# A change to a kernel

A Trainium2 kernel in Tile for eight cores. Each change is traced through the code before it is run; then its result is given, and at the end why.

## The inputs

From the reference program:

~~~python
D_MODEL = 2048
BATCH = 1
SEQ = 1024
DEPTH = 2
CHUNK = 64
Q_BLOCK = 128
N_A_LAYERS = DEPTH // 2
N_B_LAYERS = DEPTH - N_A_LAYERS
MLA_HEADS = 16
MLA_NOPE = 128
MLA_ROPE = 64
MLA_V = 128
Q_RANK = 512
KV_RANK = 512
MLA_WIDTH = MLA_HEADS * MLA_V
MLA_IN = Q_RANK + KV_RANK + MLA_ROPE + MLA_WIDTH
ROPE_THETA = 10000.0
SW_HEADS = 32
SW_KV_HEADS = 4
SW_HEAD_DIM = 64
SW_WIDTH = SW_HEADS * SW_HEAD_DIM
WINDOW = 128
WIN_CHUNKS = WINDOW // CHUNK
ALIBI_MAX_EXP = 8.0
EPS = 1e-6
NEG = -1e30
kernel_name = "yoco_mla_swa_sink_hybrid"
_drawn_inputs = setup_float32
def setup_float32(seed: int = 0) -> dict:
    key = jax.random.key(0)
    ks = jax.random.split(key, 24)
    f32 = jnp.float32
    def w(k, shape, fan_in):
        return jax.random.normal(k, shape, f32) * (fan_in ** -0.5)
    def gain(k, shape):
        return 1.0 + 0.02 * jax.random.normal(k, shape, f32)
    nA, nB = N_A_LAYERS, N_B_LAYERS
    return {
        "x": jax.random.normal(ks[0], (BATCH, SEQ, D_MODEL), f32),
        "a_norm_g": gain(ks[1], (nA, D_MODEL)),
        "a_w_in": w(ks[2], (nA, D_MODEL, MLA_IN), D_MODEL),
        "a_q_norm_g": gain(ks[3], (nA, Q_RANK)),
        "a_w_uq": w(ks[4], (nA, Q_RANK, MLA_HEADS * (MLA_NOPE + MLA_ROPE)), Q_RANK),
        "a_kv_norm_g": gain(ks[5], (nA, KV_RANK)),
        "a_w_ukv": w(ks[6], (nA, KV_RANK, MLA_HEADS * (MLA_NOPE + MLA_V)), KV_RANK),
        "a_qn_g": gain(ks[7], (nA, MLA_NOPE)),
        "a_qr_g": gain(ks[8], (nA, MLA_ROPE)),
        "a_kn_g": gain(ks[9], (nA, MLA_NOPE)),
        "a_kr_g": gain(ks[10], (nA, MLA_ROPE)),
        "a_w_o": w(ks[11], (nA, MLA_WIDTH, D_MODEL), MLA_WIDTH),
        "kv_norm_g": gain(ks[12], (D_MODEL,)),
        "w_kv": w(ks[13], (D_MODEL, 2 * SW_KV_HEADS * SW_HEAD_DIM), D_MODEL),
        "k_norm_g": gain(ks[14], (SW_HEAD_DIM,)),
        "b_norm_g": gain(ks[15], (nB, D_MODEL)),
        "b_w_in": w(ks[16], (nB, D_MODEL, 2 * SW_WIDTH), D_MODEL),
        "b_q_norm_g": gain(ks[17], (nB, SW_HEAD_DIM)),
        "b_sinks": 0.5 * jax.random.normal(ks[18], (nB, SW_HEADS), f32),
        "b_w_o": w(ks[19], (nB, SW_WIDTH, D_MODEL), SW_WIDTH),
    }
def setup_float32(seed=0):
    import zlib
    import numpy as np
    out = dict(_drawn_inputs(seed))
    spreads = {}
    factors = {'a_norm_g': 8.0,
     'a_q_norm_g': 8.0,
     'a_kv_norm_g': 8.0,
     'a_qn_g': 8.0,
     'a_qr_g': 8.0,
     'a_kn_g': 8.0,
     'a_kr_g': 8.0,
     'kv_norm_g': 8.0,
     'k_norm_g': 8.0,
     'b_norm_g': 8.0,
     'b_q_norm_g': 8.0,
     'b_sinks': 5.718}
    for name, (base, spread) in spreads.items():
        noise = np.random.default_rng([zlib.crc32(name.encode()), seed]).standard_normal(out[name].shape)
        drawn = base * np.exp(spread * noise) if base else spread * noise
        out[name] = __import__('jax').numpy.asarray(drawn.astype(out[name].dtype))
    for name, factor in factors.items():
        out[name] = (out[name] * factor).astype(out[name].dtype)
    return out
def setup_inputs():
    return {k: jnp.asarray(v).astype(jnp.bfloat16) for k, v in setup_float32(0).items()}
~~~

## The kernel

This version passes the check below. Parts that the changes do not touch are left out, as marked.

~~~python
import numpy as np
import concourse.bass as bass
import concourse.tile as tile
from concourse import mybir
ALL8 = ("core_a", "core_b", "hbm")
GROUPS = [list(range(8))]
F32 = mybir.dt.float32
F16 = mybir.dt.float16
BF16 = mybir.dt.bfloat16
AF = mybir.ActivationFunctionType
ALU = mybir.AluOpType
AX = mybir.AxisListType
EPS = 1e-6
NT = 8
def input_shard_spec():
    return {
        "x": (None, ALL8, None),
        "a_w_uq": (None, None, ALL8),
        "a_w_ukv": (None, None, ALL8),
    }
def _tables():
    pos = np.arange(1024, dtype=np.float32)
# ... lines 23 to 30 left out
    for p in range(128):
        for c in range(128):
            if p < 64:
                dist[:, p, c] = abs(p - c) if c < 64 else abs(p - (c - 64) + 64)
            else:
                dist[:, p, c] = abs(p - c)
    dist[0, :64, 64:] = 1e30
    slopes = np.float32(2.0) ** (-8.0 * np.arange(1, 33, dtype=np.float32) / np.float32(32))
    nsl = np.broadcast_to(-slopes.reshape(8, 1, 4), (8, 128, 4)).copy()
    m1 = np.zeros((128, 128), np.float32)
    m2 = np.zeros((128, 128), np.float32)
# ... lines 42 to 44 left out
def kernel(tc, ins, outs):
# ... lines 46 to 48 left out
    cs_all, cs_tok, dist_np, nsl_np, m1_np, m2_np = _tables()
    d_csall = nc.inline_tensor(cs_all.reshape(128, 1024), name="d_csall")
    d_cstok = nc.inline_tensor(cs_tok.reshape(1024, 128), name="d_cstok")
    d_dist = nc.inline_tensor(np.ascontiguousarray(dist_np.transpose(1, 0, 2)).reshape(128, 256), name="d_dist")
# ... lines 53 to 55 left out
    x = ins["x"][0]
    w_in = ins["a_w_in"][0]
    w_uq = ins["a_w_uq"][0]
    w_ukv = ins["a_w_ukv"][0]
    w_o = ins["a_w_o"][0]
# ... lines 61 to 67 left out
    with st:
        wpool = st.enter_context(tc.sbuf_pool(name="wp", bufs=10))
        cp = st.enter_context(tc.sbuf_pool(name="cp", bufs=1))
        sa = st.enter_context(ExitStack())
        A = sa.enter_context(tc.sbuf_pool(name="A", bufs=1))
        ps_mm = st.enter_context(tc.psum_pool(name="ps_mm", bufs=2))
        ps_tr = st.enter_context(tc.psum_pool(name="ps_tr", bufs=2))
        PEONLY = {mybir.EngineType.PE}
        PAD = {mybir.EngineType.PE, mybir.EngineType.Activation, mybir.EngineType.DVE}
        def hold(load, after):
            if after is not None:
                tc.add_manual_dep(
                    load.ins, after.ins.name, mybir.DependencyInfo(mybir.DependencyClass.Sync, mybir.DependencyReason.DATA), reason="after the send"
                )
        def wload(srcs, after=None):
            tiles = []
            for hf in range(2):
                t = wpool.tile([128, 8, 512], BF16, name="w", tag="w")
                for q in range(2):
                    r0 = hf * 1024 + q * 512
                    c = 0
                    for src, col0, ncol in srcs:
                        ld = nc.sync.dma_start(
                            out=t[:, q * 4 : q * 4 + 4, c : c + ncol],
                            in_=src[r0 : r0 + 512, slice(col0, col0 + ncol) if isinstance(col0, int) else bass.ds(col0, ncol)].rearrange("(k p) n -> p k n", p=128),
                        )
                        hold(ld, after)
                        c += ncol
                tiles.append(t)
            return tiles
        def wat(tiles, dt=BF16):
            return lambda kt: (tiles[kt // 8][:] if dt is BF16 else tiles[kt // 8][:].bitcast(dt))[:, kt % 8, :]
        gst = A.tile([16, 128], BF16, name="gst")
        nc.sync.dma_start(out=gst[:], in_=ins["a_norm_g"][0].rearrange("(k p) -> k p", p=128))
        xb = cp.tile([128, 2048], BF16, name="xb")
        nc.sync.dma_start(out=xb[:], in_=x[:, :])
        idbf = cp.tile([128, 384], BF16, name="idbf")
        nc.scalar.dma_start(out=idbf[:], in_=d_idbf[:, :])
        ident_bf, m1, m2 = idbf[:, 0:128], idbf[:, 128:256], idbf[:, 256:384]
        w_ckv = wat(wload([(w_in, 512, 512)]))
        w_kr_t = A.tile([128, 16, 64], BF16, name="w_kr_t")
        nc.sync.dma_start(out=w_kr_t[:], in_=w_in[:, 1024:1088].rearrange("(k p) n -> p k n", p=128))
        pid_sp = nc.sync.partition_id()
        id16 = cp.tile([128, 128], F16, name="id16")
        nc.sync.dma_start(out=id16[:], in_=d_id16[:, :])
        cs_my = A.tile([128, 128], F32, name="cs_my")
        nc.sync.dma_start(out=cs_my[:], in_=d_cstok[bass.ds(pid_sp * 128, 128), :])
        w_cq = wat(wload([(w_in, 0, 512)]))
        gst2 = A.tile([32, 128], BF16, name="gst2")
        def bcast(src, n, name, pool=A):
            t = pool.tile([128, n], BF16, name=name)
            nc.gpsimd.dma_start(out=t[:], in_=src[:].partition_broadcast(128))
            return t
# ... lines 121 to 130 left out
        w_ukv_t = A.tile([128, 4, 512], BF16, name="w_ukv_t")
        nc.sync.dma_start(out=w_ukv_t[:], in_=w_ukv.rearrange("(k p) n -> p k n", p=128))
        w_uq_t = A.tile([128, 4, 384], BF16, name="w_uq_t")
        cs_t = A.tile([128, 8, 128], F32, name="cs_t")
        eps = cp.tile([128, 1], F32, name="eps")
        nc.vector.memset(eps[:], EPS)
        one = cp.tile([128, 1], F32, name="one")
        nc.vector.memset(one[:], 1.0)
        gqk = A.tile([128, 128], F32, name="gqk")
        gqr = A.tile([128, 64], F32, name="gqr")
        gbk = cp.tile([128, 2, 64], F32, name="gbk")
        scale = 192 ** -0.5
        def rsqrt(pool, stat, n, inv_n, name):
            r = pool.tile([128, n], F32, name=name)
            nc.scalar.activation(out=r[:], in_=stat, func=AF.Ln, bias=eps[:], scale=inv_n)
            nc.scalar.activation(out=r[:], in_=r[:], func=AF.Exp, scale=-0.5)
            return r
        gT = cp.tile([128, 48], F32, name="gT")
        def gains():
            gp2 = ps_tr.tile([128, 64], BF16, name="gp2", tag="tr")
            nc.tensor.transpose(out=gp2[:, 0:32], in_=gst2[:, :], identity=ident_bf[0:32, 0:32])
            nc.vector.tensor_copy(out=gT[:, 16:48], in_=gp2[:, 0:32])
            nc.vector.scalar_tensor_tensor(out=gqk[:], in0=g_qn[:], scalar=scale, in1=g_kn[:], op0=ALU.mult, op1=ALU.mult)
            nc.vector.tensor_scalar_mul(out=gqr[:], in0=g_qr[:], scalar1=scale)
            for d in range(2):
                nc.vector.scalar_tensor_tensor(out=gbk[:, d, :], in0=g_bk[:], scalar=0.125, in1=g_bq[:], op0=ALU.mult, op1=ALU.mult)
        o_rcv = cp.tile([128, 8, 256], F16, name="o_rcv")
        sgT = cp.tile([128, 16, 128], F16, name="sgT")
        ssx = cp.tile([128, 1], F32, name="ssx")
        kv_all = cp.tile([128, 8, 1152], F16, name="kv_all")
        def silu(pool, psum, n, dst, fs=None):
            gm = pool.tile([128, n], F32, name="gm")
            if fs is None:
                nc.vector.tensor_scalar_max(out=gm[:], in0=psum, scalar1=-40.0)
            else:
                nc.vector.tensor_scalar(out=gm[:], in0=psum, scalar1=fs, scalar2=-40.0, op0=ALU.mult, op1=ALU.max)
            e = pool.tile([128, n], F32, name="ge", bufs=1)
            nc.scalar.activation(out=e[:], in_=gm[:], func=AF.Exp, scale=-1.0)
            nc.scalar.activation(out=e[:], in_=e[:], func=AF.Ln, bias=one[:], scale=1.0)
            nc.scalar.activation(out=e[:], in_=e[:], func=AF.Exp, scale=-1.0)
            nc.gpsimd.tensor_tensor(out=dst, in0=gm[:], in1=e[:], op=ALU.mult)
        q_all = cp.tile([128, 8, 1024], F16, name="q_all")
        cc = st.enter_context(
            tc.collective(replica_groups=GROUPS, shared_outs=[kv_all[:], q_all[:], o_rcv[:]], sems=12)
        )
        with tc.sbuf_pool(name="A2", bufs=2) as A2, tc.psum_pool(name="psS", bufs=2) as psS:
            kv_my = A.tile([128, 1152], F16, name="kv_my")
            q_my = A.tile([128, 1024], F16, name="q_my")
            hT = [A.tile([128, 16, 128], F16, name="hTh"), A.tile([128, 16, 128], F16, name="hTl", tag="lv")]
            junk = A.tile([128, 512], BF16, name="junk")
            ssx4 = A.tile([128, 4], F32, name="ssx4")
            jv = A.tile([128, 512], BF16, name="jv")
            def latent_mm(p, w, n, k0, k1, passes=2):
                for kt in range(k0, k1):
                    for v in range(passes):
                        nc.tensor.matmul(p[:, 0:n], hT[v][:, kt, :], w(kt), start=(kt == 0 and v == 0), stop=(kt == 15 and v == passes - 1))
            def cnorm(p, g, name):
                s = A.tile([128, 1], F32, name="s_" + name)
                nc.scalar.activation(out=junk[:, 0:512], in_=p[:, 0:512], func=AF.Square, accum_out=s[:])
                r = rsqrt(A, s[:], 1, 1.0 / 512, "r_" + name)
                cg = A.tile([128, 512], F32, name="cg_" + name, tag="cg")
                hl = A.tile([128, 2, 512], F16, name="hl_" + name)
                for b in range(2):
                    sl = slice(b * 256, b * 256 + 256)
                    nc.vector.scalar_tensor_tensor(out=cg[:, sl], in0=p[:, sl], scalar=r[:], in1=g[:, sl], op0=ALU.mult, op1=ALU.mult)
                for b in range(2):
                    sl = slice(b * 256, b * 256 + 256)
                    nc.scalar.copy(out=hl[:, 0, sl], in_=cg[:, sl])
                for b in range(2):
                    sl = slice(b * 256, b * 256 + 256)
                    nc.vector.tensor_tensor(out=hl[:, 1, sl], in0=cg[:, sl], in1=hl[:, 0, sl], op=ALU.subtract)
                return hl
            def ctrans(hl, dst):
                pt = ps_tr.tile([128, 1024], F16, name="ptc", tag="tr")
                for v in range(2):
                    for k in range(4):
                        c = (v * 4 + k) * 128
                        nc.tensor.transpose(out=pt[:, c : c + 128], in_=hl[:, v, k * 128 : k * 128 + 128], identity=id16[:])
                nc.scalar.copy(out=dst[:, 0:512], in_=pt[:, 0:512])
                nc.vector.tensor_copy(out=dst[:, 512:1024], in_=pt[:, 512:1024])
            def kr_norm(pkr):
                s = A.tile([128, 1], F32, name="s_kr")
                nc.scalar.activation(out=junk[:, 0:64], in_=pkr[:, 0:64], func=AF.Square, accum_out=s[:])
                r = rsqrt(A, s[:], 1, 1.0 / 64, "r_kr")
                krt = A.tile([128, 64], F32, name="krt")
                nc.vector.scalar_tensor_tensor(out=krt[:], in0=pkr[:, 0:64], scalar=r[:], in1=g_kr[:], op0=ALU.mult, op1=ALU.mult)
                kra = A.tile([128, 64], F32, name="kra")
                krb = A.tile([128, 64], F32, name="krb")
                nc.vector.tensor_mul(out=kra[:], in0=krt[:], in1=cs_my[:, 0:64])
                nc.vector.tensor_mul(out=krb[:, 0:32], in0=krt[:, 32:64], in1=cs_my[:, 64:96])
                nc.vector.tensor_mul(out=krb[:, 32:64], in0=krt[:, 0:32], in1=cs_my[:, 96:128])
                nc.vector.tensor_add(out=kra[:], in0=kra[:], in1=krb[:])
                krh = A.tile([128, 128], F16, name="krh")
                nc.vector.tensor_copy(out=krh[:, 0:64], in_=kra[:])
                nc.vector.tensor_sub(out=krh[:, 64:128], in0=kra[:], in1=krh[:, 0:64])
                return krh
            def h_group(k4):
                pt = ps_tr.tile([128, 4, 128], F32, name="pt", tag="tr")
                for j in range(4):
                    kt = k4 * 4 + j
                    nc.tensor.matmul(pt[:, j, :], xb[:, kt * 128 : kt * 128 + 128], dg[:, 0:128], start=True, stop=False)
                    nc.tensor.matmul(pt[:, j, :], xb[:, kt * 128 : kt * 128 + 128], dg[:, 128:256], start=False, stop=True)
                for j in range(4):
                    kt = k4 * 4 + j
                    nc.scalar.activation(out=hT[0][:, kt, :], in_=pt[:, j, :], func=AF.Copy, scale=gT[:, kt : kt + 1])
                for j in range(4):
                    kt = k4 * 4 + j
                    nc.vector.scalar_tensor_tensor(
                        out=hT[1][:, kt, :], in0=pt[:, j, :], scalar=gT[:, kt : kt + 1], in1=hT[0][:, kt, :], op0=ALU.mult, op1=ALU.subtract
                    )
            wkr = lambda kt: w_kr_t[:, kt, :]
            with tc.manual_schedule(engines=PAD):
                for b in range(2):
                    nc.scalar.activation(out=junk[:], in_=xb[:, b * 512 : b * 512 + 512], func=AF.Square, accum_out=ssx4[:, b : b + 1])
                gps = ps_tr.tile([128, 64], BF16, name="gps", tag="tr")
                nc.tensor.transpose(out=gps[:, 0:16], in_=gst[:, :], identity=ident_bf[0:16, 0:16])
                for b in range(2, 4):
                    sl = slice(b * 512, b * 512 + 512)
# ... lines 249 to 252 left out
                rhi = A.tile([128, 1], BF16, name="rhi")
                nc.vector.tensor_copy(out=rhi[:], in_=rx[:])
                rlo = A.tile([128, 1], F32, name="rlo")
                dg = A.tile([128, 256], BF16, name="dg")
# ... lines 257 to 259 left out
                pkv = ps_mm.tile([128, 512], F32, name="pmm", tag="mm")
                pkr = ps_mm.tile([128, 512], F32, name="pmm", tag="mm")
                h_group(0)
                h_group(1)
                latent_mm(pkv, w_ckv, 512, 0, 4)
                h_group(2)
                latent_mm(pkv, w_ckv, 512, 4, 8)
                h_group(3)
                latent_mm(pkv, w_ckv, 512, 8, 16)
                hl = cnorm(pkv, g_ckv, "kv")
                latent_mm(pkr, wkr, 64, 0, 16)
                krh = kr_norm(pkr)
                pcq = ps_mm.tile([128, 512], F32, name="pmm", tag="mm")
                latent_mm(pcq, w_cq, 512, 0, 4)
                ctrans(hl, kv_my)
                latent_mm(pcq, w_cq, 512, 4, 6)
                ptk = ps_tr.tile([128, 128], F16, name="ptk", tag="tr")
                nc.tensor.transpose(out=ptk[:], in_=krh[:], identity=id16[:])
                nc.vector.tensor_copy(out=kv_my[:, 1024:1152], in_=ptk[:])
                latent_mm(pcq, w_cq, 512, 6, 16)
                hlq = cnorm(pcq, g_cq, "q")
            inc = cc.remote_dma_broadcast_einops(kv_all[:], kv_my[:], remote_sem=cc.sems[0], repeat="R p f -> S p R f")
            cc.wait_inc(cc.sems[0], inc, acquire=[kv_all[:]])
            kv_trig = cc.last_trigger
            gates, sgb, pgs = {}, {}, {}
            def gate_load(b, after):
                gates[b] = wat(wload([(w_in, 1088 + b * 512, 512)], after))
            def gate(b):
                p = ps_mm.tile([128, 512], F32, name="pmm", tag="mm")
                c = (b % 2) * 256
                for kt in range(16):
                    nc.tensor.matmul(p[:, 0:256], hT[0][:, kt, :], gates[b // 2](kt)[:, c : c + 256], start=(kt == 0), stop=(kt == 15))
                pgs[b] = p
            def gate_act(b):
                sg = A2.tile([128, 256], F16, name="sg")
                silu(A2, pgs.pop(b)[:, 0:256], 256, sg[:])
                sgb[b] = sg
            def gate_tr(b):
                pt = ps_tr.tile([128, 2, 128], F16, name="ptg", tag="tr")
                for j in range(2):
                    nc.tensor.transpose(out=pt[:, j, :], in_=sgb[b][:, j * 128 : j * 128 + 128], identity=id16[:])
                nc.scalar.copy(out=sgT[:, b * 2 : b * 2 + 2, :], in_=pt[:])
            gate_load(0, None)
            hold(nc.sync.dma_start(out=w_uq_t[:], in_=w_uq.rearrange("(k p) n -> p k n", p=128)), kv_trig)
            hold(nc.sync.dma_start(out=cs_t[:], in_=d_csall[:, :].rearrange("p (t n) -> p t n", t=8)), kv_trig)
            KT = A.tile([128, 4, 1024], F16, name="KT")
            V = A.tile([128, 8, 256], F16, name="V", tag="lv")
            o_snd = A.tile([128, 8, 256], F16, name="o_snd")
            R, QTs, Ss, Os, PTs = {}, {}, {}, {}, {}
            PK, PQ, KS = {}, {}, {}
            def projK(t):
                pk = ps_mm.tile([128, 512], F32, name="pmm", tag="mm")
                for v in range(2):
                    for k in range(4):
                        nc.tensor.matmul(
                            pk[:, 0:256],
                            kv_all[:, t, (v * 4 + k) * 128 : (v * 4 + k + 1) * 128],
                            w_ukv_t[:, k, :].rearrange("p (h c) -> p h c", h=2)[:, :, 0:128],
                            start=(v + k == 0), stop=(v == 1 and k == 3),
                        )
                for k in range(4):
                    nc.tensor.matmul(
                        pk[:, 256:512],
                        kv_all[:, t, k * 128 : (k + 1) * 128],
                        w_ukv_t[:, k, :].rearrange("p (h c) -> p h c", h=2)[:, :, 128:256],
                        start=(k == 0), stop=(k == 3),
                    )
                PK[t] = pk
            def projQ(t):
                pq = ps_mm.tile([128, 512], F32, name="pmm", tag="mm")
                for v in range(2):
                    for k in range(4):
                        nc.tensor.matmul(
                            pq[:, 0:384],
                            q_all[:, t, (v * 4 + k) * 128 : (v * 4 + k + 1) * 128],
                            w_uq_t[:, k, :],
                            start=(v + k == 0), stop=(v == 1 and k == 3),
                        )
                PQ[t] = pq
            def normK_act(t):
                pk = PK[t]
                sk = A2.tile([128, 2], F32, name="sk")
                for h in range(2):
                    nc.scalar.activation(out=junk[:, 0:128], in_=pk[:, h * 128 : h * 128 + 128], func=AF.Square, accum_out=sk[:, h : h + 1])
                rk = rsqrt(A2, sk[:], 2, 1.0 / 128, "rk")
                ks = A2.tile([128, 4, 128], F16, name="ks")
                for h in range(2):
                    nc.scalar.activation(out=ks[:, h, :], in_=pk[:, h * 128 : h * 128 + 128], func=AF.Copy, scale=rk[:, h : h + 1])
                KS[t] = (ks, rk)
            def normK_dve(t):
                pk = PK.pop(t)
                ks, rk = KS[t]
                for h in range(2):
                    nc.vector.scalar_tensor_tensor(
                        out=ks[:, 2 + h, :], in0=pk[:, h * 128 : h * 128 + 128], scalar=rk[:, h : h + 1], in1=ks[:, h, :], op0=ALU.mult, op1=ALU.subtract
                    )
                nc.vector.tensor_copy(out=V[:, t, :], in_=pk[:, 256:512])
            def normK(t):
                normK_act(t)
                normK_dve(t)
            def normQ(t):
                pq = PQ.pop(t)
                sq = A2.tile([128, 4], F32, name="sqs")
                for h in range(2):
                    nc.scalar.activation(out=junk[:, 0:128], in_=pq[:, h * 192 : h * 192 + 128], func=AF.Square, accum_out=sq[:, h : 1 + h])
                    nc.scalar.activation(
                        out=junk[:, 0:64], in_=pq[:, h * 192 + 128 : h * 192 + 192], func=AF.Square, scale=2.0 ** 0.5, accum_out=sq[:, 2 + h : 3 + h]
                    )
                rq = rsqrt(A2, sq[:], 4, 1.0 / 128, "rq")
                qs = A2.tile([128, 2, 128], F16, name="qs")
                qr = A2.tile([128, 2, 64], F32, name="qr")
                for h in range(2):
                    nc.vector.scalar_tensor_tensor(
                        out=qr[:, h, :], in0=pq[:, h * 192 + 128 : h * 192 + 192], scalar=rq[:, 2 + h : 3 + h], in1=gqr[:], op0=ALU.mult, op1=ALU.mult
                    )
                for h in range(2):
                    nc.vector.scalar_tensor_tensor(
                        out=qs[:, h, :], in0=pq[:, h * 192 : h * 192 + 128], scalar=rq[:, h : 1 + h], in1=gqk[:], op0=ALU.mult, op1=ALU.mult
                    )
                qa = A2.tile([128, 2, 64], F32, name="qa")
                qb = A2.tile([128, 2, 64], F32, name="qb")
                cb = lambda lo, hi: cs_t[:, t, lo:hi].unsqueeze(1).to_broadcast([128, 2, hi - lo])
                nc.gpsimd.tensor_tensor(out=qb[:, :, 0:32], in0=qr[:, :, 32:64], in1=cb(64, 96), op=ALU.mult)
                nc.gpsimd.tensor_tensor(out=qb[:, :, 32:64], in0=qr[:, :, 0:32], in1=cb(96, 128), op=ALU.mult)
                nc.gpsimd.tensor_tensor(out=qa[:], in0=qr[:], in1=cb(0, 64), op=ALU.mult)
                qrd = A2.tile([128, 2, 2, 64], F16, name="qrd")
                for d in range(2):
                    nc.gpsimd.tensor_tensor(out=qrd[:, :, d, :], in0=qa[:], in1=qb[:], op=ALU.add)
                R[t] = (qs, qrd)
            def trans(t):
                ks, _ = KS.pop(t)
                qs, qrd = R.pop(t)
                pt = ps_tr.tile([128, 1024], F16, name="ptq", tag="tr")
                for j in range(4):
                    nc.tensor.transpose(out=pt[:, j * 128 : j * 128 + 128], in_=ks[:, j, :], identity=id16[:])
                for h in range(2):
                    nc.tensor.transpose(out=pt[:, 512 + h * 128 : 640 + h * 128], in_=qs[:, h, :], identity=id16[:])
                for h in range(2):
                    nc.tensor.transpose(out=pt[:, 768 + h * 128 : 896 + h * 128], in_=qrd[:, h, :, :].rearrange("p a b -> p (a b)"), identity=id16[:])
                nc.vector.tensor_copy(out=KT[:, :, t * 128 : t * 128 + 128], in_=pt[:, 0:512].rearrange("p (a b) -> p a b", a=4))
                QT = A2.tile([128, 4, 128], F16, name="QT")
                nc.scalar.copy(out=QT[:].rearrange("p a b -> p (a b)"), in_=pt[:, 512:1024])
                QTs[t] = QT
            def scores(t, h):
                QT = QTs[t]
                nk = (t + 1) * 128
                S = psS.tile([128, 1024], F32, name="S", tag="S%d" % h, bufs=1)
                for k0 in range(0, nk, 512):
                    k1 = min(nk, k0 + 512)
                    last = k1 == nk
                    nc.tensor.matmul(S[:, k0:k1], QT[:, h, :], KT[:, h, k0:k1], start=True, stop=False)
                    nc.tensor.matmul(S[:, k0:k1], QT[:, h, :], KT[:, 2 + h, k0:k1], start=False, stop=False)
                    nc.tensor.matmul(S[:, k0:k1], QT[:, 2 + h, :], kv_all[:, k0 // 128 : k1 // 128, 1024:1152], start=False, stop=not last)
                    if last:
                        nc.tensor.matmul(S[:, nk - 128 : nk], m1, m2, start=False, stop=True)
                nm = A2.tile([128, 1], F32, name="nm%d" % h)
                nc.vector.tensor_reduce(out=nm[:], in_=S[:, 0:nk], axis=AX.X, op=ALU.max, negate=True)
                Ss[t, h] = (S, nm)
            def smax(t, h):
                S, nm = Ss[t, h]
                nk = (t + 1) * 128
                P = A2.tile([128, 1024], F16, name="P%d" % h, bufs=1)
                l = A2.tile([128, 1], F32, name="l%d" % h)
                nc.scalar.activation(out=P[:, 0:nk], in_=S[:, 0:nk], func=AF.Exp, bias=nm[:], accum_out=l[:])
                Ss[t, h] = (S, P, l)
            def ptrans(t, h):
                S, P, l = Ss[t, h]
                nk = (t + 1) * 128
                pt = ps_tr.tile([128, 1024], F16, name="ptp", tag="tr")
                for j in range(t + 1):
                    nc.tensor.transpose(out=pt[:, j * 128 : j * 128 + 128], in_=P[:, j * 128 : j * 128 + 128], identity=id16[:])
                PT = A2.tile([128, 1024], F16, name="PT%d" % h, bufs=1)
                nc.vector.tensor_copy(out=PT[:, 0:nk], in_=pt[:, 0:nk])
                rl = A2.tile([128, 1], F32, name="rl%d" % h)
                nc.vector.reciprocal(out=rl[:], in_=l[:])
                PTs[t, h] = (PT, rl)
            def pv(t, h):
                S, P, l = Ss.pop((t, h))
                PT, rl = PTs.pop((t, h))
                po = S[:, 0:128]
                for j in range(t + 1):
                    nc.tensor.matmul(po, PT[:, j * 128 : j * 128 + 128], V[:, j, h * 128 : h * 128 + 128], start=(j == 0), stop=(j == t))
                if h == 0:
                    Os[t] = A2.tile([128, 256], F16, name="ob")
                nc.scalar.activation(out=Os[t][:, h * 128 : h * 128 + 128], in_=po, func=AF.Copy, scale=rl[:])
            def otr(t):
                o = Os.pop(t)
                pt = ps_tr.tile([128, 256], F16, name="pto", tag="tr")
                for h in range(2):
                    nc.tensor.transpose(out=pt[:, h * 128 : h * 128 + 128], in_=o[:, h * 128 : h * 128 + 128], identity=id16[:])
                nc.vector.tensor_copy(out=o_snd[:, t, :], in_=pt[:])
            with tc.manual_schedule(engines=PAD):
                gains()
                gate(0)
                ctrans(hlq, q_my)
                inc = cc.remote_dma_broadcast_einops(q_all[:], q_my[:], remote_sem=cc.sems[1], repeat="R p f -> S p R f")
                cc.wait_inc(cc.sems[1], inc, acquire=[q_all[:]])
                q_trig = cc.last_trigger
                gate_load(1, q_trig)
                gate_load(2, q_trig)
                gate_load(3, q_trig)
                gate_act(0)
                gate(1)
                gate_act(1)
                projK(0)
                normK(0)
                gate_tr(0)
                projK(1)
                normK(1)
                gate_tr(1)
                projQ(0)
                normQ(0)
                projQ(1)
                normQ(1)
                projK(2)
                trans(0)
                normK(2)
                scores(0, 0)
                scores(0, 1)
                smax(0, 0)
                smax(0, 1)
                projQ(2)
                trans(1)
                normQ(2)
                for t in range(NT):
                    nx = t + 1 < NT
                    pr = t + 3 < NT
                    ptrans(t, 0)
                    if pr:
                        projK(t + 3)
                    else:
                        gate(t)
                    pv(t, 0)
                    if t + 2 < NT:
                        trans(t + 2)
                    if pr:
                        normK_act(t + 3)
                    if nx:
                        scores(t + 1, 0)
                    ptrans(t, 1)
                    if pr:
                        normK_dve(t + 3)
                    else:
                        gate_act(t)
                    if nx:
                        smax(t + 1, 0)
                    if pr:
                        projQ(t + 3)
                    pv(t, 1)
                    if pr:
                        normQ(t + 3)
                    if 2 <= t <= 4:
                        gate(t)
                        gate_act(t)
                    if t >= 3:
                        gate_tr(t - 1)
                    if nx:
                        scores(t + 1, 1)
                        smax(t + 1, 1)
                    otr(t)
                gate_tr(7)
            inc = cc.remote_dma_broadcast_einops(o_rcv[:], o_snd[:], remote_sem=cc.sems[2], rearrange="R p S f -> S p R f")
            cc.wait_inc(cc.sems[2], inc, acquire=[o_rcv[:]])
        sa.close()
        with tc.sbuf_pool(name="B", bufs=1) as B, tc.sbuf_pool(name="B2", bufs=2) as B2, tc.psum_pool(name="psB", bufs=1) as psB:
            wo = [wat(wload([(w_o, b * 512, 512)])) for b in range(4)]
            dist = B.tile([128, 2, 128], F32, name="dist")
            nc.sync.dma_start(out=dist[:], in_=d_dist[:, :].rearrange("p (a b) -> p a b", a=2))
            nsl = B.tile([128, 4], F32, name="nsl")
            nc.sync.dma_start(out=nsl[:], in_=d_nsl[bass.ds(pid_sp * 128, 128), :])
            sinks = B.tile([128, 4], BF16, name="sinks")
            nc.sync.dma_start(out=sinks[:], in_=ins["b_sinks"][0, bass.ds(pid_sp * 4, 4)].partition_broadcast(128))
            t_bin = wload([(b_in, pid_sp * 256, 256), (b_in, pid_sp * 256 + 2048, 256)])
            wkv = B.tile([128, 16, 128], BF16, name="wkv")
            kvh = pid_sp // 2
            for d in range(2):
                nc.sync.dma_start(
                    out=wkv[:, :, d * 64 : d * 64 + 64],
                    in_=w_kv[:, bass.ds(kvh * 64 + d * 256, 64)].rearrange("(k p) n -> p k n", p=128),
                )
            w_in2 = wat(t_bin, F16)
            w_bin = wat(t_bin)
            wkv16 = wkv[:].bitcast(F16)
            for kt in range(16):
                nc.vector.tensor_scalar_mul(out=w_in2(kt), in0=w_bin(kt), scalar1=gT[:, 32 + kt : 33 + kt])
                nc.vector.tensor_scalar_mul(out=wkv16[:, kt, :], in0=wkv[:, kt, :], scalar1=gT[:, 16 + kt : 17 + kt])
            ogT = B.tile([128, 16, 128], F16, name="ogT")
            for c in range(4):
# ... lines 548 to 551 left out
            x1 = B.tile([128, 2048], F32, name="x1")
            ss = B.tile([128, 4], F32, name="ss4")
            jk = B.tile([128, 512], BF16, name="jk")
            s0 = B.tile([128, 1], F32, name="s0")
            is0 = B.tile([128, 1], F32, name="is0")
            snd3 = B.tile([128, 514], F16, name="snd3")
            pieces = [q_all[:, :, 0:512], q_all[:, :, 512:1024], kv_all[:, :, 0:512], kv_all[:, :, 512:1026]]
            xss = {}
            def wo_mm(b):
                sl = slice(b * 512, b * 512 + 512)
                p = ps_mm.tile([128, 512], F32, name="pmm", tag="mm")
                for kt in range(16):
                    nc.tensor.matmul(p[:], ogT[:, kt, :], wo[b](kt), start=(kt == 0), stop=(kt == 15))
                nc.vector.tensor_add(out=x1[:, sl], in0=p[:], in1=xb[:, sl])
                nc.scalar.activation(out=jk[:], in_=x1[:, sl], func=AF.Square, accum_out=ss[:, b : b + 1])
                if b == 0:
                    t0 = B.tile([128, 1], F32, name="t0")
# ... lines 569 to 572 left out
                xs = B2.tile([128, 512], F16, name="xs")
                nc.vector.tensor_scalar_mul(out=xs[:], in0=x1[:, sl], scalar1=s0[:])
                xss[b] = xs
            def wo_tr(b):
                xs = xss.pop(b)
                pt = ps_tr.tile([128, 512], F16, name="ptx", tag="tr")
                for j in range(4):
                    nc.tensor.transpose(out=pt[:, j * 128 : j * 128 + 128], in_=xs[:, j * 128 : j * 128 + 128], identity=id16[:])
                if b < 3:
                    snd = B.tile([128, 512], F16, name="snd%d" % b)
                    nc.vector.tensor_copy(out=snd[:], in_=pt[:])
                else:
                    snd = snd3
                    s1 = B.tile([128, 1], F32, name="s1")
                    nc.vector.tensor_reduce(out=s1[:], in_=ss[:], axis=AX.X, op=ALU.add)
                    r1 = rsqrt(B, s1[:], 1, 1.0 / 2048, "r1")
                    f1 = B.tile([128, 1], F32, name="f1")
# ... lines 590 to 594 left out
                cc.wait_inc(cc.sems[3 + b], inc, acquire=[pieces[b]])
            def h2(kt, t):
                src = (q_all, kv_all)[kt // 8]
                return src[:, t, (kt % 8) * 128 : (kt % 8) * 128 + 128]
            fT = B.tile([128, 8], F32, name="fT")
            efT = B.tile([128, 8], F32, name="efT")
            KA = B.tile([128, 8, 128], F16, name="KA")
            KB = B.tile([128, 8, 128], F16, name="KB")
            Va = B.tile([128, 8, 64], F16, name="Va")
            Vb = B.tile([128, 8, 64], F16, name="Vb")
            nc.gpsimd.memset(KA[:, 0, 64:128], 0.0)
            nc.gpsimd.memset(Va[64:128, 0, :], 0.0)
            o2_snd = B.tile([128, 8, 256], F16, name="o2_snd")
            PQ, PG, QN, QT2, SB, PT2, OG, SG = {}, {}, {}, {}, {}, {}, {}, {}
            def f_prep():
                nc.vector.tensor_add(out=fT[:], in0=kv_all[:, :, 1024], in1=kv_all[:, :, 1025])
                rf = B.tile([128, 8], F32, name="rf")
                nc.vector.reciprocal(out=rf[:], in_=fT[:])
                nc.vector.scalar_tensor_tensor(out=efT[:], in0=rf[:], scalar=EPS, in1=rf[:], op0=ALU.mult, op1=ALU.mult)
            def qkv(t, k0, k1):
                if k0 == 0:
                    PQ[t] = ps_mm.tile([128, 512], F32, name="pmm", tag="mm")
                p = PQ[t]
                for kt in range(k0, k1):
                    nc.tensor.matmul(p[:, 0:256], h2(kt, t), w_in2(kt)[:, 0:256], start=(kt == 0), stop=False)
                    nc.tensor.matmul(p[:, 256:384], h2(kt, t), wkv16[:, kt, :], start=False, stop=(kt == 15))
            def qnorm(t):
                p = PQ.pop(t)
                sq = B2.tile([128, 320], F32, name="sq")
                nc.scalar.activation(out=sq[:], in_=p[:, 0:320], func=AF.Square)
                s5 = B2.tile([128, 5], F32, name="s5")
                nc.vector.tensor_reduce(out=s5[:], in_=sq[:].rearrange("p (h d) -> p h d", d=64), axis=AX.X, op=ALU.add)
                nc.scalar.activation(out=s5[:], in_=s5[:], func=AF.Ln, bias=efT[:, t : t + 1], scale=1.0 / 64)
                r5 = B2.tile([128, 5], F32, name="r5")
                nc.scalar.activation(out=r5[:], in_=s5[:], func=AF.Exp, scale=-0.5)
                qn = B2.tile([128, 6, 64], F16, name="qn")
# ... lines 631 to 641 left out
            def T(t):
                qn = QN.pop(t)
                pt = ps_tr.tile([128, 3, 128], F16, name="ptq2", tag="tr")
                for j in (2, 0, 1):
                    nc.tensor.transpose(out=pt[:, j, :], in_=qn[:, 2 * j : 2 * j + 2, :].rearrange("p a b -> p (a b)"), identity=id16[:])
                qt = B2.tile([128, 2, 128], F16, name="QT2")
                nc.vector.tensor_copy(out=KB[:, t, :], in_=pt[:, 2, :])
                nc.vector.tensor_copy(out=qt[:], in_=pt[:, 0:2, :])
                nc.gpsimd.tensor_copy(out=KA[:, t, 0:64], in_=KB[:, t, 0:64])
                if t + 1 < NT:
                    nc.gpsimd.tensor_copy(out=KA[:, t + 1, 64:128], in_=KB[:, t, 64:128])
                QT2[t] = qt
            def S2(t):
                qt = QT2.pop(t)
                S = [psB.tile([128, 2, 128], F32, name="S2%d" % e) for e in range(2)]
# ... lines 657 to 660 left out
                sb = B2.tile([128, 4, 128], F32, name="sb")
# ... lines 662 to 665 left out
                m4 = B2.tile([128, 4], F32, name="m4")
                nc.vector.tensor_reduce(out=m4[:], in_=sb[:], axis=AX.X, op=ALU.max)
                nm = B2.tile([128, 4], F32, name="nm")
                nc.vector.tensor_max(out=m4[:], in0=m4[:], in1=sinks[:])
                nc.vector.tensor_scalar_mul(out=nm[:], in0=m4[:], scalar1=-1.0)
                es = B2.tile([128, 4], F32, name="es")
                nc.vector.tensor_add(out=es[:], in0=nm[:], in1=sinks[:])
                P2 = B2.tile([128, 4, 128], F16, name="P2")
                l4 = B2.tile([128, 4], F32, name="l4")
# ... lines 675 to 677 left out
                rl = B2.tile([128, 4], F32, name="rl")
# ... lines 679 to 681 left out
            def X2(t):
                P2, rl = SB[t]
                pt = ps_tr.tile([128, 4, 128], F16, name="ptp2", tag="tr")
                for h in range(4):
                    nc.tensor.transpose(out=pt[:, h, :], in_=P2[:, h, :], identity=id16[:])
                PT = B2.tile([128, 4, 128], F16, name="PT2")
                nc.scalar.copy(out=PT[:], in_=pt[:])
                PT2[t] = PT
            def O2(t):
                P2, rl = SB.pop(t)
                PT = PT2.pop(t)
                po = psB.tile([128, 4, 64], F32, name="po2", tag="po2")
                for h in range(4):
                    nc.tensor.matmul(po[0:64, h, :], PT[:, h, 0:64], Va[:, t, :], start=True, stop=True)
                    nc.tensor.matmul(po[64:128, h, :], PT[:, h, 64:128], Vb[:, t, :], start=True, stop=True)
                on = B2.tile([128, 4, 64], F16, name="on")
                nc.vector.tensor_tensor(out=on[:], in0=po[:], in1=rl[:].unsqueeze(2).to_broadcast([128, 4, 64]), op=ALU.mult)
                og = B2.tile([128, 256], F16, name="og2")
                nc.vector.tensor_mul(out=og[:], in0=on[:].rearrange("p a b -> p (a b)"), in1=SG.pop(t)[:])
                OG[t] = og
            def gate2_mm(t, k0, k1):
                if k0 == 0:
                    PG[t] = psB.tile([128, 256], F32, name="pg", tag="pg")
                for kt in range(k0, k1):
                    nc.tensor.matmul(PG[t][:], h2(kt, t), w_in2(kt)[:, 256:512], start=(kt == 0), stop=(kt == 15))
            def gate2(t):
                sg = B2.tile([128, 256], F16, name="sg2", bufs=3)
                silu(B2, PG.pop(t)[:], 256, sg[:], fs=fT[:, t : t + 1])
                SG[t] = sg
            def G2(t):
                og = OG.pop(t)
                pt = ps_tr.tile([128, 256], F16, name="ptg2", tag="tr")
                for j in range(2):
                    nc.tensor.transpose(out=pt[:, j * 128 : j * 128 + 128], in_=og[:, j * 128 : j * 128 + 128], identity=id16[:])
                nc.vector.tensor_copy(out=o2_snd[:, t, :], in_=pt[:])
# ... lines 717 to 758 left out
            for b in range(4):
                sl = slice(b * 512, b * 512 + 512)
                p = ps_mm.tile([128, 512], F32, name="pmm", tag="mm")
                for kt in range(16):
                    nc.tensor.matmul(p[:], o_rcv[:, kt // 2, (kt % 2) * 128 : (kt % 2) * 128 + 128], bwo[b](kt), start=(kt == 0), stop=(kt == 15))
                ob = B2.tile([128, 512], BF16, name="ob")
# ... lines 765 to 770 left out
~~~

## The check

Each version is built for the chip and then run in the instruction-level simulator with its race detector on. The run must end, and the outputs must be finite and agree with the reference within bounds. A version can fail by a data race, a semaphore race, a deadlock, NaN or inf, wrong values, a read of memory that it has not written, or a refusal by the build. The simulator fills memory that was never written with NaN and refuses most reads of bytes that still belong to an earlier tile. Tile gives a tile its slot at its first write; tiles of one tag take their slots in the order in which the code first writes them, while other ready work may be reordered; a deadlock over slots is found when the kernel is built.

## Change 1, to the kernel above

~~~diff
--- before.py
+++ after.py
@@ -73,7 +73,7 @@
         ps_mm = st.enter_context(tc.psum_pool(name="ps_mm", bufs=2))
         ps_tr = st.enter_context(tc.psum_pool(name="ps_tr", bufs=2))
         PEONLY = {mybir.EngineType.PE}
-        PAD = {mybir.EngineType.PE, mybir.EngineType.Activation, mybir.EngineType.DVE}
+        PAD = {mybir.EngineType.PE, mybir.EngineType.Activation, mybir.EngineType.DVE, mybir.EngineType.Pool}
         def hold(load, after):
             if after is not None:
                 tc.add_manual_dep(
@@ -200,14 +200,14 @@
                     sl = slice(b * 256, b * 256 + 256)
                     nc.vector.tensor_tensor(out=hl[:, 1, sl], in0=cg[:, sl], in1=hl[:, 0, sl], op=ALU.subtract)
                 return hl
-            def ctrans(hl, dst):
-                pt = ps_tr.tile([128, 1024], F16, name="ptc", tag="tr")
-                for v in range(2):
-                    for k in range(4):
-                        c = (v * 4 + k) * 128
-                        nc.tensor.transpose(out=pt[:, c : c + 128], in_=hl[:, v, k * 128 : k * 128 + 128], identity=id16[:])
-                nc.scalar.copy(out=dst[:, 0:512], in_=pt[:, 0:512])
-                nc.vector.tensor_copy(out=dst[:, 512:1024], in_=pt[:, 512:1024])
+            def ctrans(hl, dst, v):
+                pt = ps_tr.tile([128, 512], F16, name="ptc", tag="tr")
+                for k in range(4):
+                    nc.tensor.transpose(out=pt[:, k * 128 : k * 128 + 128], in_=hl[:, v, k * 128 : k * 128 + 128], identity=id16[:])
+                if v == 0:
+                    nc.scalar.copy(out=dst[:, 0:512], in_=pt[:])
+                else:
+                    nc.vector.tensor_copy(out=dst[:, 512:1024], in_=pt[:])
             def kr_norm(pkr):
                 s = A.tile([128, 1], F32, name="s_kr")
                 nc.scalar.activation(out=junk[:, 0:64], in_=pkr[:, 0:64], func=AF.Square, accum_out=s[:])
@@ -265,17 +265,20 @@
                 h_group(2)
                 latent_mm(pkv, w_ckv, 512, 4, 8)
                 h_group(3)
-                latent_mm(pkv, w_ckv, 512, 8, 16)
+                latent_mm(pkv, w_ckv, 512, 8, 12)
+                latent_mm(pkr, wkr, 64, 0, 16)
+                latent_mm(pkv, w_ckv, 512, 12, 16)
+                krh = kr_norm(pkr)
                 hl = cnorm(pkv, g_ckv, "kv")
-                latent_mm(pkr, wkr, 64, 0, 16)
-                krh = kr_norm(pkr)
                 pcq = ps_mm.tile([128, 512], F32, name="pmm", tag="mm")
-                latent_mm(pcq, w_cq, 512, 0, 4)
-                ctrans(hl, kv_my)
-                latent_mm(pcq, w_cq, 512, 4, 6)
+                latent_mm(pcq, w_cq, 512, 0, 3)
                 ptk = ps_tr.tile([128, 128], F16, name="ptk", tag="tr")
                 nc.tensor.transpose(out=ptk[:], in_=krh[:], identity=id16[:])
-                nc.vector.tensor_copy(out=kv_my[:, 1024:1152], in_=ptk[:])
+                nc.scalar.copy(out=kv_my[:, 1024:1152], in_=ptk[:])
+                latent_mm(pcq, w_cq, 512, 3, 5)
+                ctrans(hl, kv_my, 0)
+                latent_mm(pcq, w_cq, 512, 5, 6)
+                ctrans(hl, kv_my, 1)
                 latent_mm(pcq, w_cq, 512, 6, 16)
                 hlq = cnorm(pcq, g_cq, "q")
             inc = cc.remote_dma_broadcast_einops(kv_all[:], kv_my[:], remote_sem=cc.sems[0], repeat="R p f -> S p R f")
@@ -283,12 +286,18 @@
             kv_trig = cc.last_trigger
             gates, sgb, pgs = {}, {}, {}
             def gate_load(b, after):
-                gates[b] = wat(wload([(w_in, 1088 + b * 512, 512)], after))
+                t = wpool.tile([128, 16, 256], BF16, name="w", tag="w")
+                for q in range(2):
+                    ld = nc.sync.dma_start(
+                        out=t[:, q * 8 : q * 8 + 8, :],
+                        in_=w_in[q * 1024 : q * 1024 + 1024, 1088 + b * 256 : 1344 + b * 256].rearrange("(k p) n -> p k n", p=128),
+                    )
+                    hold(ld, after)
+                gates[b] = t
             def gate(b):
                 p = ps_mm.tile([128, 512], F32, name="pmm", tag="mm")
-                c = (b % 2) * 256
                 for kt in range(16):
-                    nc.tensor.matmul(p[:, 0:256], hT[0][:, kt, :], gates[b // 2](kt)[:, c : c + 256], start=(kt == 0), stop=(kt == 15))
+                    nc.tensor.matmul(p[:, 0:256], hT[0][:, kt, :], gates[b][:, kt, :], start=(kt == 0), stop=(kt == 15))
                 pgs[b] = p
             def gate_act(b):
                 sg = A2.tile([128, 256], F16, name="sg")
@@ -299,9 +308,9 @@
                 for j in range(2):
                     nc.tensor.transpose(out=pt[:, j, :], in_=sgb[b][:, j * 128 : j * 128 + 128], identity=id16[:])
                 nc.scalar.copy(out=sgT[:, b * 2 : b * 2 + 2, :], in_=pt[:])
-            gate_load(0, None)
-            hold(nc.sync.dma_start(out=w_uq_t[:], in_=w_uq.rearrange("(k p) n -> p k n", p=128)), kv_trig)
-            hold(nc.sync.dma_start(out=cs_t[:], in_=d_csall[:, :].rearrange("p (t n) -> p t n", t=8)), kv_trig)
+            nc.sync.dma_start(out=w_uq_t[:], in_=w_uq.rearrange("(k p) n -> p k n", p=128))
+            nc.sync.dma_start(out=cs_t[:], in_=d_csall[:, :].rearrange("p (t n) -> p t n", t=8))
+            gate_load(0, kv_trig)
             KT = A.tile([128, 4, 1024], F16, name="KT")
             V = A.tile([128, 8, 256], F16, name="V", tag="lv")
             o_snd = A.tile([128, 8, 256], F16, name="o_snd")
@@ -436,12 +445,12 @@
             def pv(t, h):
                 S, P, l = Ss.pop((t, h))
                 PT, rl = PTs.pop((t, h))
-                po = S[:, 0:128]
+                po = ps_tr.tile([128, 128], F32, name="po", tag="tr")
                 for j in range(t + 1):
-                    nc.tensor.matmul(po, PT[:, j * 128 : j * 128 + 128], V[:, j, h * 128 : h * 128 + 128], start=(j == 0), stop=(j == t))
+                    nc.tensor.matmul(po[:], PT[:, j * 128 : j * 128 + 128], V[:, j, h * 128 : h * 128 + 128], start=(j == 0), stop=(j == t))
                 if h == 0:
                     Os[t] = A2.tile([128, 256], F16, name="ob")
-                nc.scalar.activation(out=Os[t][:, h * 128 : h * 128 + 128], in_=po, func=AF.Copy, scale=rl[:])
+                nc.scalar.activation(out=Os[t][:, h * 128 : h * 128 + 128], in_=po[:], func=AF.Copy, scale=rl[:])
             def otr(t):
                 o = Os.pop(t)
                 pt = ps_tr.tile([128, 256], F16, name="pto", tag="tr")
@@ -450,72 +459,78 @@
                 nc.vector.tensor_copy(out=o_snd[:, t, :], in_=pt[:])
             with tc.manual_schedule(engines=PAD):
                 gains()
-                gate(0)
-                ctrans(hlq, q_my)
+                ctrans(hlq, q_my, 0)
+                ctrans(hlq, q_my, 1)
                 inc = cc.remote_dma_broadcast_einops(q_all[:], q_my[:], remote_sem=cc.sems[1], repeat="R p f -> S p R f")
                 cc.wait_inc(cc.sems[1], inc, acquire=[q_all[:]])
                 q_trig = cc.last_trigger
-                gate_load(1, q_trig)
-                gate_load(2, q_trig)
-                gate_load(3, q_trig)
-                gate_act(0)
-                gate(1)
-                gate_act(1)
+                for b in range(1, 8):
+                    gate_load(b, q_trig)
                 projK(0)
                 normK(0)
-                gate_tr(0)
                 projK(1)
                 normK(1)
-                gate_tr(1)
+                gate(0)
+                gate_act(0)
+                projK(2)
+                normK_act(2)
+                normK_dve(2)
                 projQ(0)
                 normQ(0)
+                gate_tr(0)
                 projQ(1)
                 normQ(1)
-                projK(2)
                 trans(0)
-                normK(2)
+                projQ(2)
                 scores(0, 0)
                 scores(0, 1)
                 smax(0, 0)
                 smax(0, 1)
-                projQ(2)
+                normQ(2)
                 trans(1)
-                normQ(2)
                 for t in range(NT):
                     nx = t + 1 < NT
                     pr = t + 3 < NT
+                    if nx:
+                        scores(t + 1, 0)
                     ptrans(t, 0)
                     if pr:
                         projK(t + 3)
-                    else:
+                    elif t == 5 or t == 6:
                         gate(t)
+                    if nx:
+                        smax(t + 1, 0)
                     pv(t, 0)
+                    if pr:
+                        normK_act(t + 3)
+                    if nx:
+                        scores(t + 1, 1)
+                    ptrans(t, 1)
+                    if pr:
+                        normK_dve(t + 3)
+                    elif t == 5 or t == 6:
+                        gate_act(t)
                     if t + 2 < NT:
                         trans(t + 2)
                     if pr:
-                        normK_act(t + 3)
+                        projQ(t + 3)
+                    elif t == 6:
+                        gate(7)
                     if nx:
-                        scores(t + 1, 0)
-                    ptrans(t, 1)
-                    if pr:
-                        normK_dve(t + 3)
-                    else:
-                        gate_act(t)
-                    if nx:
-                        smax(t + 1, 0)
-                    if pr:
-                        projQ(t + 3)
+                        smax(t + 1, 1)
                     pv(t, 1)
                     if pr:
                         normQ(t + 3)
-                    if 2 <= t <= 4:
-                        gate(t)
-                        gate_act(t)
-                    if t >= 3:
+                    elif t == 6:
+                        gate_act(7)
+                    if t <= 4:
+                        if t >= 1:
+                            gate_tr(t)
+                        if t < 4:
+                            gate(t + 1)
+                            gate_act(t + 1)
+                    if t >= 6:
                         gate_tr(t - 1)
-                    if nx:
-                        scores(t + 1, 1)
-                        smax(t + 1, 1)
                     otr(t)
                 gate_tr(7)
             inc = cc.remote_dma_broadcast_einops(o_rcv[:], o_snd[:], remote_sem=cc.sems[2], rearrange="R p S f -> S p R f")
~~~

### Trace

1. The hunks in order.
 - `PAD` gains the Pool engine, so Pool order is pinned in both `manual_schedule` blocks that use `PAD`.
 - `ctrans` now takes `v` and uses a [128, 512] F16 tile of tag "tr" per half.
 - First block: `pkr` matmuls move between the `pkv` ones, `kr_norm` runs before `cnorm`, the `ptk` copy moves to ScalarE, and `ctrans` is split in two.
 - `gate_load`/`gate`: one [128, 16, 256] BF16 tile of tag "w" per gate, eight gates.
 - The loads of `w_uq_t` and `cs_t` lose their hold, and `gate_load(0)` gains one.
 - `pv`: `po` becomes a "tr" tile instead of a slice of `S`.
 - Second block: the prologue and the loop over `t` are reordered (tags "mm", "tr", "ks", "qs", "qrd", "sg", S0/S1, P0/P1).

2. `ctrans` halves. v=0 writes `dst[:, 0:512]` and v=1 writes `dst[:, 512:1024]`, each from hl[:, v, k*128...]. Old c = (v*4+k)*128 gives the same columns. 512 F16 is 1 KiB, inside one bank. All four calls pass `v`. The bytes of `kv_my` and `q_my` are fully written.

3. First block. "mm" has two slots: `pkv`, `pkr`, then `pcq`. Is `pcq` stuck? It waits for one of the two to be read out. `kr_norm(pkr)` needs all `pkr` matmuls, which stand before the last `pkv` ones on the PE, and nothing in it needs `pcq`. `pkv` and `pkr` are in separate banks, so the `start` flag of `pkr` clears no bits of the open `pkv` group; the Trainium skill (PSUM) confines the clear to the written bank. `nc.scalar.copy(out=kv_my[:, 1024:1152], in_=ptk[:])` is a ScalarE read of PSUM, legal. "tr" here: ptk, then two ptc, each read soon after it is written, by ops that wait on no later tile.

4. Gate weights. Tile size: 16*256*2 = 8192 B, and the old one was 8*512*2 = 8192 B. Count in tag "w" up to the gate loads: 2 + 2 + 8 = 12 tiles against 10 slots, as before. Tiles 11 and 12 take the slots of `w_ckv`, read only in the first block. Columns: 1088 + b*256 to 1344 + b*256; b=7 gives 2880 to 3136, and MLA_IN is 512+512+64+2048 = 3136. Row q*1024 + k*128 + p lands at kt = q*8 + k, which matches `gates[b][:, kt, :]`. Every gate 0 to 7 is loaded before its use: `for b in range(1, 8)` follows gate 0.

5. Dropping the holds on `w_uq_t` and `cs_t` only lets them start sooner; both tiles are single and fresh. The hold on gate 0 refers to `kv_trig`, which is defined above it and needs nothing from a gate.

6. `pv` and PSUM space. Banks: "mm" 2, "tr" 2, S0 and S1 two each, total 8; `po` adds none, being 512 B in a "tr" slot. After the change `S` is freed by `smax`, so `scores(t + 1, 0)` at the top of trip t is free to write: `smax(t, 0)` ran a trip earlier. P0 has one slot: `smax(t+1, 0)` comes after `ptrans(t, 0)`. PT0 has one: `ptrans(t, 0)` comes after `pv(t-1, 0)`. The h=1 pair is ordered the same way.

7. Prologue, "ks". The allocation is `ks = A2.tile([128, 4, 128], F16, name="ks")` in `tc.sbuf_pool(name="A2", bufs=2)`, with no `bufs` of its own, so two slots. A slot is freed once the transposes of `trans(t)` have read it. Old code order: normK(0), normK(1), trans(0), normK(2). New order: normK(0) takes slot 0, normK(1) slot 1, then `normK_act(2)` writes a third tile, while `trans(0)` comes after projQ(0), normQ(0), gate_tr(0), projQ(1), normQ(1). Does ScalarE's copy into ks(2) wait for ever?

8. ScalarE, in pinned order: ..., gate_act(0), the Squares and rsqrt of normK_act(2), then the Copy into ks(2), then the Squares of normQ(0). The Copy waits for the ks transposes of trans(0). Those four come first in `trans`, before the ones that need `qs` and `qrd`, so a dependence on normQ(0) through `qs` does not by itself close the loop. The PE has to reach them first.

9. PE, in pinned order after projK(2): projQ(0), gate_tr(0), projQ(1), trans(0). "mm" slots, two: PK0 and PK1 are read by normK(0) and normK(1) and freed. gate(0) takes one, and projK(2) takes the other. projQ(0) takes gate(0)'s slot, freed by the `tensor_scalar_max` of `silu`. gate_tr(0) needs `sg`, made by ScalarE work that stands before normK_act(2), and passes. projQ(1) needs one more release: either PK[2] or PQ[0].

10. PK[2] is read by the blocked Copy itself (`in_=pk[:, h * 128 ...]`) and by normK_dve(2), which also needs `ks[:, h, :]`. It cannot be freed. PQ[0] is read by the Squares of normQ(0), which stand behind the Copy on ScalarE. It cannot be freed either. So projQ(1) blocks the PE, trans(0) stands behind it, ks(0) is never released, and the Copy never starts. The cycle is closed: Copy into ks(2) → trans(0) → projQ(1) → "mm" slot → normK(2) or normQ(0) → Copy into ks(2).

11. Could ks(1) free a slot instead? It is read by trans(1), later still. Could reordering break the cycle? PE, ScalarE and VectorE are all in `PAD`, so the block keeps the written order on each.

12. Loop, briefly. From trip 0 on, `normK_act(t + 3)` stands before `trans(t + 2)`, with only ks(t+2) and ks(t+3) live: two, which fits. `qs` and `qrd`: trans(t+2) precedes normQ(t+3), so two live. QT: trans(t+2) replaces QT(t), whose scores are past. `sg` in trip 6: gate_act(7) makes a third tile with gate_tr(5) still to come; Pool waits there for a PE transpose that needs only sg(5), while the PE work between does not depend on sg(7), so no cycle. Each of gates 0 to 7 gets gate, act and tr once: tr(1..4) in trips 1..4, tr(5) and tr(6) in trips 6 and 7, tr(7) after the loop.

13. Weighing. The data layout, shapes, space and flags hold in the changed parts that are printed. The one fault is the three live "ks" tiles on two slots, certain under the pinned order and met before the loop starts. Slots are settled while the kernel is built, so the forecast is that the build will report a deadlock there, before any value is computed.

Verdict before the run: it deadlocks (chance of passing: 4 in 100).

### Result

The version deadlocked.

~~~text
concourse.bass_interp.DeadlockException: Deadlock detected!
Tile ks_581 (needed by I-582, InstActivation from kernel.py::356) is waiting for a slot of tag 'ks' (without tag= or offset=, a tile's tag is its name) of pool 'A2' (bufs=2); all of that tag's slots are held by ks_506, ks_531.
Tile pmm_622 (needed by I-623, InstMatmult from kernel.py::341) is waiting for a slot of tag 'mm' of pool 'ps_mm' (bufs=2); all of that tag's slots are held by pmm_562, pmm_587.
Tile w_1767 (needed by I-1768, InstDMACopy from kernel.py::90) is waiting for a slot of tag 'w' (without tag= or offset=, a tile's tag is its name) of pool 'wp' (bufs=10); all of that tag's slots are held by w_1758, w_1761, w_1764, w_466, w_469, w_472, w_475, w_478, w_481, w_484.
If the tiles on a line above must be live at the same time, raise bufs= for their tag or give some of them another tag.
Core 0, ins I-583, InstActivation from kernel.py::356 deadlocked waiting for instruction I-582, InstActivation from kernel.py::356 to start in instruction I-583
Core 0, ins I-584, InstTensorScalarPtr from kernel.py::362 deadlocked waiting for instruction I-583, InstActivation from kernel.py::356 to complete in instruction I-584
Core 0, ins I-584, InstTensorScalarPtr from kernel.py::362 deadlocked waiting for instruction I-582, InstActivation from kernel.py::356 to complete in instruction I-584
Core 0, ins I-585, InstTensorScalarPtr from kernel.py::362 deadlocked waiting for instruction I-584, InstTensorScalarPtr from kernel.py::362 to start in instruction I-585
Core 0, ins I-586, InstTensorCopy from kernel.py::365 deadlocked waiting for instruction I-584, InstTensorScalarPtr from kernel.py::362 to start in instruction I-586
Core 0, ins I-586, InstTensorCopy from kernel.py::365 deadlocked waiting for instruction I-585, InstTensorScalarPtr from kernel.py::362 to start in instruction I-586
[cut]
~~~

## Trying a fix

Step 10 found it: `ks_581` is the tile of `normK_act(2)`, `ks_506` and `ks_531` those of tiles 0 and 1, and `pmm_622` is projQ(1)'s, behind PK[2] and PQ[0]. `w_1767` only waits downstream. A repair must free ks(0) first; moving two calls costs no SBUF.

~~~diff
--- before.py
+++ after.py
@@ -474,6 +474,4 @@
                 gate_act(0)
                 projK(2)
-                normK_act(2)
-                normK_dve(2)
                 projQ(0)
                 normQ(0)
@@ -482,4 +480,6 @@
                 normQ(1)
                 trans(0)
+                normK_act(2)
+                normK_dve(2)
                 projQ(2)
                 scores(0, 0)
~~~

ks(2) is now first written after the transposes that free ks(0). PK[2] holds one "mm" slot longer, but projQ(0), projQ(1) and projQ(2) pass through the other, so two slots suffice. The third `sg` tile of trip 6 waits for gate_tr(5), which the PE can reach. No space is added. The main risk is a later fault that the deadlock hid; the counted tags show none. Chance of passing: 88 in 100.

The patched version passed the check.

The run confirms that with `trans(0)` ahead of `normK_act(2)` the build and check pass; the patched version was not run on a chip. It cures the fault, since ks(0) is released before ks(2) needs a slot. It gives up the early K norm of tile 2, back after `trans(0)` as in the kernel. "A repair must free ks(0) first" is false: a third "ks" slot would let the Copy start.

## Why change 1 failed

The rule is that, in a pinned order, the first write of a third live tile on two slots must not stand ahead of the work that frees a slot when that work, or work pinned ahead of it, waits for the blocked write or for something behind it. The third `sg` tile of trip 6 also stands ahead of `gate_tr(5)`, which frees its slot, and is safe because nothing up to that transpose waits for the blocked write. The two slots and the pinned order are in the code, and the message confirms them. The passing kernel has the same `ks` line; `trans(0)` before `normK(2)` protected it there.

On a chip. The build stops while the instructions are being ordered, so no program exists and nothing reaches a chip.

The trace in hindsight. The trace reached the cause; steps 7, 8 and 10 decided it and hold, and step 9 holds but for its words on `sg`, mended below. The message also names tag "w", a wait that the trace did not foresee.

Step 12 has a false count: "trans(t+2) precedes normQ(t+3), so two live". In the loop `trans(t + 2)` has already released its `qs` and `qrd`, so one of each is live when `normQ(t + 3)` has written; two are live only in the prologue.

Step 9 says of `sg` that it is "made by ScalarE work". It is written by Pool, in the `nc.gpsimd.tensor_tensor` of `silu`, from the ScalarE result. That work too stands before the blocked Copy, so `gate_tr(0)` still passes.

The trace judged the twelve "w" tiles on ten slots, the third `sg` tile of trip 6 and the `S` reuse safe. The patched version keeps all three and passes. No deciding step rested on left-out lines.

To carry over. When a pinned prologue is reordered so that a producer moves ahead of the consumer that frees its tag, count the live tiles of that tag against its slots, then check whether the path to that consumer has a wait, here the PE's on "mm", that only the blocked work or work pinned behind it can end.
